# A change to a kernel

A Trainium2 kernel in Tile for eight cores. Each change is traced through the code before it is run; then its result is given, and at the end why.

## The inputs

From the reference program:

~~~python
D_MODEL = 2048
BATCH = 1
SEQ = 512
DEPTH = 1
HEAD_DIM = 128
N_HEADS = D_MODEL // HEAD_DIM
DIFF_HEADS = N_HEADS // 4
FOX_HEADS = (N_HEADS - DIFF_HEADS) // 2
SB_HEADS = N_HEADS - DIFF_HEADS - FOX_HEADS
DIFF_QK_DIM = HEAD_DIM // 2
FOX_W = FOX_HEADS * HEAD_DIM
SB_W = SB_HEADS * HEAD_DIM
DIFF_W = DIFF_HEADS * HEAD_DIM
DIFF_QK_W = DIFF_HEADS * 2 * DIFF_QK_DIM
MIX_W = FOX_W + SB_W + DIFF_W
SPLIT_SIZES = (FOX_W, FOX_W, FOX_W, FOX_W,
               SB_W, SB_W, SB_W, SB_W,
               DIFF_QK_W, DIFF_QK_W, DIFF_W, DIFF_W,
               FOX_HEADS)
VALUE_COLS = (False, False, True, False,
              False, False, True, False,
              False, False, True, False,
              False)
IN_W = sum(SPLIT_SIZES)
Q_BLOCK = 128
DEEPNORM_ALPHA = (2 * DEPTH) ** 0.25
DEEPNORM_BETA = (8 * DEPTH) ** -0.25
LN_EPS = 1e-5
SUBLN_EPS = 1e-5
NEG_INF = -1e30
kernel_name = "hybrid_fox_stickbreak_diffattn_deepnorm"
def setup_float32(seed: int = 0) -> dict:
    key = jax.random.key(0)
    ks = jax.random.split(key, 8)
    x = jax.random.normal(ks[0], (BATCH, SEQ, D_MODEL), jnp.float32)
    col_scale = jnp.concatenate([
        jnp.full((n,), DEEPNORM_BETA if is_v else 1.0, jnp.float32)
        for n, is_v in zip(SPLIT_SIZES, VALUE_COLS)])
    w_in = jax.random.normal(ks[1], (DEPTH, D_MODEL, IN_W), jnp.float32) * (D_MODEL ** -0.5) * col_scale
    b_f = jax.random.uniform(ks[2], (DEPTH, FOX_HEADS), jnp.float32, 1.0, 5.0)
    diff_lambda = 0.1 * jax.random.normal(ks[3], (DEPTH, 4, DIFF_QK_DIM), jnp.float32)
    diff_subln_g = 1.0 + 0.02 * jax.random.normal(ks[4], (DEPTH, HEAD_DIM), jnp.float32)
    w_out = jax.random.normal(ks[5], (DEPTH, MIX_W, D_MODEL), jnp.float32) * (MIX_W ** -0.5) * DEEPNORM_BETA
    ln_g = 1.0 + 0.02 * jax.random.normal(ks[6], (DEPTH, D_MODEL), jnp.float32)
    ln_b = 0.02 * jax.random.normal(ks[7], (DEPTH, D_MODEL), jnp.float32)
    return {"x": x, "w_in": w_in, "b_f": b_f, "diff_lambda": diff_lambda,
            "diff_subln_g": diff_subln_g, "w_out": w_out, "ln_g": ln_g, "ln_b": ln_b}
def setup_float32(seed=0):
    import zlib
    import numpy as np
    out = dict(_drawn_inputs(seed))
    spreads = {}
    factors = {'b_f': 26.68, 'diff_lambda': 8.0, 'diff_subln_g': 32.197, 'ln_g': 7.761, 'ln_b': 7.89}
    for name, (base, spread) in spreads.items():
        noise = np.random.default_rng([zlib.crc32(name.encode()), seed]).standard_normal(out[name].shape)
        drawn = base * np.exp(spread * noise) if base else spread * noise
        out[name] = __import__('jax').numpy.asarray(drawn.astype(out[name].dtype))
    for name, factor in factors.items():
        out[name] = (out[name] * factor).astype(out[name].dtype)
    return out
def setup_inputs():
    return {k: jnp.asarray(v).astype(jnp.bfloat16) for k, v in setup_float32(0).items()}
~~~

## The kernel

This version passes the check below.

~~~python
import math
import numpy as np
import concourse.bass as bass
from concourse import mybir
BF = mybir.dt.bfloat16
F32 = mybir.dt.float32
ALU = mybir.AluOpType
ACT = mybir.ActivationFunctionType
AX = mybir.AxisListType
GROUPS = [list(range(8))]
CORES = ("core_a", "core_b", "hbm")
BIG = 1e30
ALPHA = 2.0 ** 0.25
LAM_INIT = 0.8 - 0.6 * math.exp(0.0)
def input_shard_spec():
    return {
        "w_out": (None, None, CORES),
        "ln_g": (None, CORES),
        "ln_b": (None, CORES),
    }
def kernel(tc, ins, outs):
    nc = tc.nc
    out = outs[0]
    x = ins["x"][0]
    w_in = ins["w_in"][0]
    pid = nc.partition_id()
    kind_idx = (pid * 11) >> 5
    def within(v, hi):
        return nc.s_assert_within(v, 0, hi, skip_runtime_bounds_check_because="pid is in range(8)")
    slopes = nc.inline_tensor(
        np.array([[0, 0]] * 6 + [[2.0 ** -2, 2.0 ** -4], [2.0 ** -6, 2.0 ** -8]], dtype=np.float32), name="slopes")
    from contextlib import ExitStack
    with ExitStack() as es:
        cp = es.enter_context(tc.sbuf_pool(name="const", bufs=1))
        wk = es.enter_context(tc.sbuf_pool(name="work", bufs=3))
        pp = es.enter_context(tc.psum_pool(name="ps", bufs=8))
        def bank(dt=F32):
            return pp.tile([128, 512 if dt == F32 else 1024], dt, name="bank", tag="bank")
        wv = w_in.rearrange("(k p) c -> p k c", p=128)
        xv = x.rearrange("(a p) d -> p a d", p=128)
        xT = cp.tile([128, 16, 512], BF, name="xT")
        chunks = [(0, 2), (2, 4), (4, 8), (8, 12), (12, 16)]
        wg = cp.tile([128, 16, 258], BF, name="wg")
        wqk = cp.tile([128, 16, 2, 256], BF, name="wqk")
        wvv = cp.tile([128, 16, 256], BF, name="wvv")
        wo = cp.tile([128, 16, 256], BF, name="wo")
        xres = cp.tile([128, 4, 256], BF, name="xres")
        lng = cp.tile([128, 256], BF, name="lng")
        lnb = cp.tile([128, 256], BF, name="lnb")
        bfb = cp.tile([128, 2], BF, name="bfb")
        slp = cp.tile([128, 2], F32, name="slp")
        lpb = cp.tile([128, 4, 64], BF, name="lpb")
        sgb = cp.tile([128, 128], BF, name="sgb")
        base = pid * 256 + kind_idx * 2304
        step = 768 - (kind_idx >> 1) * 256
        cols = [within(base + step * s_ if s_ else base, 8192 - 256) for s_ in range(4)]
        p3 = pid & 3
        fcol = (p3 - ((p3 + 1) >> 2)) * 2
        def xload(k0, k1):
            nc.sync.dma_start_transpose(out=xT[:, k0:k1, :], in_=x[:, k0 * 128:k1 * 128])
        def wload(eng, k0, k1):
            ks = slice(k0, k1)
            for s_ in range(2):
                eng.dma_start(out=wqk[:, ks, s_, :], in_=wv[:, ks, bass.ds(cols[s_], 256)])
        xload(0, 2)
        xload(2, 4)
        wload(nc.scalar, 0, 2)
        xload(4, 8)
        wload(nc.scalar, 2, 4)
        xload(8, 12)
        wload(nc.scalar, 4, 8)
        xload(12, 16)
        wload(nc.scalar, 8, 12)
        wload(nc.scalar, 12, 16)
        nc.sync.dma_start(out=bfb[:], in_=ins["b_f"][0:1, bass.ds(within(fcol, 4), 2)].to_broadcast([128, 2]))
        nc.sync.dma_start(out=slp[:], in_=slopes[bass.ds(within(pid, 7), 1), :].to_broadcast([128, 2]))
        nc.sync.dma_start(out=lpb[:].rearrange("p a b -> p (a b)"), in_=ins["diff_lambda"].rearrange("o a b -> o (a b)").to_broadcast([128, 256]))
        nc.sync.dma_start(out=sgb[:], in_=ins["diff_subln_g"][0:1, :].to_broadcast([128, 128]))
        nc.sync.dma_start(out=wg[:, 0:8, 0:256], in_=wv[:, 0:8, bass.ds(cols[3], 256)])
        nc.sync.dma_start(out=wg[:, :, 256:258], in_=wv[:, :, bass.ds(within(fcol + 8192, 8196), 2)])
        nc.sync.dma_start(out=wg[:, 8:16, 0:256], in_=wv[:, 8:16, bass.ds(cols[3], 256)])
        nc.sync.dma_start(out=wvv[:, 0:8, :], in_=wv[:, 0:8, bass.ds(cols[2], 256)])
        nc.sync.dma_start(out=wvv[:, 8:16, :], in_=wv[:, 8:16, bass.ds(cols[2], 256)])
        nc.sync.dma_start(out=wo[:], in_=ins["w_out"][0].rearrange("(k p) c -> p k c", p=128))
        nc.sync.dma_start(out=xres[:], in_=xv[:, :, bass.ds(within(pid * 256, 1792), 256)])
        nc.sync.dma_start(out=lng[:], in_=ins["ln_g"][0:1, :].to_broadcast([128, 256]))
        nc.sync.dma_start(out=lnb[:], in_=ins["ln_b"][0:1, :].to_broadcast([128, 256]))
        ident = cp.tile([128, 128], BF, name="ident")
        identf = cp.tile([128, 128], F32, name="identf")
        nc.gpsimd.memset(identf[:], 1.0)
        nc.gpsimd.affine_select(out=identf[:], in_=identf[:], compare_op=ALU.is_equal, fill=0.0, base=0, pattern=[[-1, 128]], channel_multiplier=1)
        nc.vector.tensor_copy(ident[:], identf[:])
        mqk = cp.tile([128, 128], BF, name="mqk")
        nc.gpsimd.memset(mqk[:], 0.0)
        nc.gpsimd.affine_select(out=mqk[:], in_=mqk[:], compare_op=ALU.is_ge, fill=BIG, base=0, pattern=[[-1, 128]], channel_multiplier=1)
        m01 = cp.tile([128, 128], BF, name="m01")
        nc.gpsimd.memset(m01[:], 1.0)
        nc.gpsimd.affine_select(out=m01[:], in_=m01[:], compare_op=ALU.is_gt, fill=0.0, base=0, pattern=[[1, 128]], channel_multiplier=-1)
        ntri = cp.tile([128, 128], BF, name="ntri")
        nc.gpsimd.memset(ntri[:], -1.0)
        nc.gpsimd.affine_select(out=ntri[:], in_=ntri[:], compare_op=ALU.is_ge, fill=0.0, base=0, pattern=[[-1, 128]], channel_multiplier=1)
        nones = cp.tile([128, 128], BF, name="nones")
        nc.vector.memset(nones[:], -1.0)
        sel = cp.tile([2, 2, 128], F32, name="sel")
        nc.gpsimd.memset(sel[:], -1.0)
        nc.gpsimd.affine_select(out=sel[:], in_=sel[:], compare_op=ALU.is_equal, fill=0.0, base=0, pattern=[[-1, 2], [0, 128]], channel_multiplier=1)
        ones2 = cp.tile([2, 512], F32, name="ones2")
        nc.vector.memset(ones2[:], 1.0)
        zero = cp.tile([128, 512], BF, name="zero")
        nc.vector.memset(zero[:], 0.0)
        epsc = cp.tile([128, 1], F32, name="epsc")
        nc.vector.memset(epsc[:], 1e-5)
        it = cp.tile([128, 512], F32, name="it")
        nc.gpsimd.iota(it[:], pattern=[[1, 512]], base=0, channel_multiplier=0, allow_small_or_imprecise_dtypes=True)
        Bt = [cp.tile([128, 512], F32, name=f"Bt{h}") for h in range(2)]
        sg4 = cp.tile([128, 2, 128], F32, name="sg4")
        for h in range(2):
            nc.gpsimd.tensor_scalar(out=Bt[h][:], in0=it[:], scalar1=slp[:, h:h + 1], scalar2=-1.0, op0=ALU.mult, op1=ALU.mult)
            nc.gpsimd.affine_select(out=Bt[h][:, 384:512], in_=Bt[h][:, 384:512], compare_op=ALU.is_ge, fill=BIG, base=0, pattern=[[-1, 128]], channel_multiplier=1)
        for h in range(2):
            nc.gpsimd.tensor_scalar(out=sg4[:, h, :], in0=sgb[:], scalar1=1.0 - LAM_INIT, scalar2=None, op0=ALU.mult)
        mine = [cp.tile([128, 2, 128], BF, name=f"mine{j}") for j in range(4)]
        allo = [cp.tile([128, 8, 2, 128], BF, name=f"allo{j}") for j in range(4)]
        st = [cp.tile([128, 6], F32, name=f"st{j}") for j in range(4)]
        allst = [cp.tile([128, 8, 6], F32, name=f"allst{j}") for j in range(4)]
        fin = [cp.tile([128, 256], BF, name=f"fin{j}") for j in range(4)]
        allfin = [cp.tile([128, 8, 256], BF, name=f"allfin{j}") for j in range(4)]
        def arm(cc, kind, root):
            sems = cc.sems
            npd = 2 if kind == "diff" else 1
            qs = {"fox": -(128 ** -0.5), "sb": 128 ** -0.5, "diff": -(64 ** -0.5)}[kind]
            nc.scalar.preload_act_table_set("natural_log_exp_and_others")
            Bb = [wk.tile([128, 512], F32, name=f"B{h}", bufs=1) for h in range(2)] if kind == "fox" else Bt
            qT, kT = [], []
            for h in range(2):
                qT.append(wk.tile([128, 512], BF, name=f"qT{h}", bufs=1))
                kT.append(wk.tile([128, 512], BF, name=f"kT{h}", bufs=1))
                nc.scalar.mul(qT[h][:], qk[0, h][:], qs)
                nc.vector.tensor_copy(kT[h][:], qk[1, h][:])
            if kind == "diff":
                pr = wk.tile([128, 2, 64], F32, name="pr", bufs=1)
                lpv = lpb[:].rearrange("p (a b) d -> p a b d", b=2)
                nc.vector.tensor_mul(pr[:], lpv[:, :, 0, :], lpv[:, :, 1, :])
                ls = wk.tile([128, 2], F32, name="ls", bufs=1)
                nc.vector.tensor_reduce(out=ls[:], in_=pr[:], axis=AX.X, op=ALU.add)
                nc.scalar.activation(ls[:], ls[:], ACT.Exp)
                nlam = wk.tile([128, 1], F32, name="nlam", bufs=1)
                nc.vector.tensor_scalar(out=nlam[:], in0=ls[:, 0:1], scalar1=ls[:, 1:2], scalar2=-1.0, op0=ALU.subtract, op1=ALU.mult)
                nc.vector.tensor_scalar(out=nlam[:], in0=nlam[:], scalar1=-LAM_INIT, scalar2=None, op0=ALU.add)
            ng = 258 if kind == "fox" else 256
            gsb = wk.tile([128, 4, 258], F32, name="gsb", bufs=1)
            def gproj(a):
                ps = bank()
                for k in range(16):
                    nc.tensor.matmul(ps[:, 0:ng], xT[:, k, a * 128:(a + 1) * 128], wg[:, k, 0:ng], start=k == 0, stop=k == 15)
                    if k < 15:
                        yield
                if a % 2 == 0:
                    nc.scalar.copy(gsb[:, a, 0:ng], ps[:, 0:ng])
                else:
                    nc.vector.tensor_copy(gsb[:, a, 0:ng], ps[:, 0:ng])
                nc.gpsimd.tensor_scalar(out=gc[:, a, :], in0=gsb[:, a, 0:256], scalar1=-40.0, scalar2=None, op0=ALU.max)
            gs = wk.tile([128, 4, 256], F32, name="gs", bufs=1)
            gc = wk.tile([128, 4, 256], F32, name="gc", bufs=1)
            def silu(a):
                nc.scalar.activation(gc[:, a, :], gc[:, a, :], ACT.Exp, scale=-1.0)
                nc.scalar.activation(gc[:, a, :], gc[:, a, :], ACT.Ln, bias=1.0)
                nc.scalar.activation(gc[:, a, :], gc[:, a, :], ACT.Exp, scale=-1.0)
                nc.gpsimd.tensor_mul(gs[:, a, :], gc[:, a, :], gsb[:, a, 0:256])
                if kind == "diff":
                    nc.gpsimd.tensor_mul(gs[:, a, :], gs[:, a, :], sg4[:].rearrange("p c d -> p (c d)"))
            vs = wk.tile([128, 4, 256], BF, name="vs", bufs=1)
            def vproj(a):
                ps = bank()
                for k in range(16):
                    nc.tensor.matmul(ps[:, 0:256], xT[:, k, a * 128:(a + 1) * 128], wvv[:, k, :], start=k == 0, stop=k == 15)
                    if k < 15:
                        yield
                nc.vector.tensor_copy(vs[:, a, :], ps[:, 0:256])
            Y = {}
            def out1(i):
                y = bank()
                for c in range(8):
                    for h in range(2):
                        nc.tensor.matmul(y[:, 0:256], allo[i][:, c, h, :], wo[:, 2 * c + h, :], start=c + h == 0, stop=c + h == 8)
                        if c + h < 8:
                            yield
                t = wk.tile([128, 256], F32, name="t", bufs=4)
                nc.vector.scalar_tensor_tensor(out=t[:], in0=xres[:, i, :], scalar=ALPHA, in1=y[:, 0:256], op0=ALU.mult, op1=ALU.add)
                nc.vector.bn_stats(st[i][:], t[:])
                inc = cc.remote_dma_broadcast_einops(allst[i][:], st[i][:], remote_sem=sems[4 + i], repeat="R p f -> S p R f")
                cc.wait_inc(sems[4 + i], inc, acquire=[allst[i][:]])
                Y[i] = t
            if kind == "fox":
                fills = [gproj(0), gproj(1), vproj(0), gproj(2), vproj(1), gproj(3), vproj(2), vproj(3)]
            elif kind == "diff":
                fills = [gproj(0), vproj(0), gproj(1), vproj(1), gproj(2), gproj(3), vproj(2), vproj(3)]
            else:
                fills = [gproj(0), vproj(0), gproj(1), vproj(1), gproj(2), vproj(2), gproj(3), vproj(3)]
            fills += [out1(i) for i in range(4)]
            sent = set()
            def fill(n):
                while n and fills and not (len(fills) <= 4 and 4 - len(fills) not in sent):
                    n -= 1
                    try:
                        next(fills[0])
                    except StopIteration:
                        fills.pop(0)
            def out2(i):
                t = Y[i]
                ag = wk.tile([128, 2], F32, name="ag", bufs=4)
                nc.vector.bn_aggr(ag[:], allst[i][:].rearrange("p a b -> p (a b)"))
                rs = wk.tile([128, 1], F32, name="rs", bufs=4)
                nc.scalar.activation(rs[:], ag[:, 1:2], ACT.Ln, bias=epsc[:])
                nc.scalar.activation(rs[:], rs[:], ACT.Exp, scale=-0.5)
                nc.vector.scalar_tensor_tensor(out=t[:], in0=t[:], scalar=ag[:, 0:1], in1=lng[:], op0=ALU.subtract, op1=ALU.mult)
                nc.vector.scalar_tensor_tensor(out=fin[i][:], in0=t[:], scalar=rs[:], in1=lnb[:], op0=ALU.mult, op1=ALU.add)
                w = 4 if root else 256
                if root:
                    nc.scalar.dma_start(out=out[0, i * 128:(i + 1) * 128, 0:256], in_=fin[i][:])
                inc = cc.remote_dma_broadcast_einops(allfin[i][:, :, 0:w], fin[i][:, 0:w], remote_sem=sems[8 + i], repeat="R p f -> S p R f")
                cc.wait_inc(sems[8 + i], inc, acquire=[allfin[i][:]])
                if root:
                    nc.sync.dma_start(out=out[0, i * 128:(i + 1) * 128, 256:2048].rearrange("p (r f) -> p r f", r=7), in_=allfin[i][:, 1:8, :])
            U = {}
            def Smm(u):
                h, i = u % 2, u // 2
                n = 128 * (i + 1)
                qsl = slice(i * 128, (i + 1) * 128)
                if kind == "sb":
                    z = bank()
                    for kb in range(i + 1):
                        nc.tensor.matmul(z[:, kb * 128:(kb + 1) * 128], kT[h][:, kb * 128:(kb + 1) * 128], qT[h][:, qsl], start=True, stop=True, skip_group_check=True)
                    U[u] = z
                    return
                U[u] = []
                for c in range(npd):
                    dsl = slice(c * 64, (c + 1) * 64) if kind == "diff" else slice(0, 128)
                    s = bank()
                    nc.tensor.matmul(s[:, 0:n], qT[h][dsl, qsl], kT[h][dsl, 0:n], start=True, stop=kind == "diff", skip_group_check=True)
                    if kind == "fox":
                        nc.tensor.matmul(s[:, n - 128:n], ident[:], mqk[:], start=False, stop=True, skip_group_check=True)
                    U[u].append(s)
            def Ssoft(u):
                h, i = u % 2, u // 2
                n = 128 * (i + 1)
                if kind == "sb":
                    z = U[u]
                    e = wk.tile([128, 512], F32, name="L", bufs=4)
                    nc.vector.tensor_scalar(out=e[:, 0:n], in0=z[:, 0:n], scalar1=40.0, scalar2=None, op0=ALU.min)
                    nc.scalar.activation(e[:, 0:n], e[:, 0:n], ACT.Exp)
                    nc.scalar.activation(e[:, 0:n], e[:, 0:n], ACT.Ln, bias=1.0)
                    U[u] = (z, e)
                    return
                Ps = []
                den = wk.tile([128, 2], F32, name="den", bufs=8)
                for c, s in enumerate(U[u]):
                    L = wk.tile([128, 512], F32, name="L", bufs=4)
                    mn = wk.tile([128, 1], F32, name="mn", bufs=4)
                    nc.vector.tensor_tensor_reduce(L[:, 0:n], s[:, 0:n], Bb[h][:, 512 - n:512] if kind == "diff" else Bb[h][:, 0:n], 1.0, 3.0e38, ALU.add, ALU.min, mn[:])
                    P = wk.tile([128, 512], BF, name="P", bufs=8)
                    nc.scalar.activation(P[:, 0:n], L[:, 0:n], ACT.Exp, bias=mn[:], scale=-1.0, accum_out=den[:, c:c + 1])
                    Ps.append(P)
                U[u] = (Ps, den)
            def M(u):
                h, i = u % 2, u // 2
                n = 128 * (i + 1)
                if kind == "sb":
                    z, e = U[u]
                    sp = wk.tile([128, 512], BF, name="spb", bufs=4)
                    nc.vector.tensor_max(sp[:, 0:n], z[:, 0:n], e[:, 0:n])
                    nc.vector.tensor_mul(sp[:, n - 128:n], sp[:, n - 128:n], m01[:])
                    U[u] = (z, sp)
                    return
                Ps, den = U[u]
                rd = wk.tile([128, 2], F32, name=f"rd{u}", bufs=1)
                nc.vector.reciprocal(rd[:, 0:1], den[:, npd - 1:npd])
                A = Ps[0]
                if kind == "diff":
                    e2 = wk.tile([128, 1], F32, name=f"e2{u}", bufs=1)
                    nc.vector.scalar_tensor_tensor(out=e2[:], in0=den[:, 0:1], scalar=1e-5, in1=den[:, 0:1], op0=ALU.mult, op1=ALU.mult)
                    r1 = wk.tile([128, 1], F32, name="r1", bufs=4)
                    nc.vector.scalar_tensor_tensor(out=r1[:], in0=rd[:, 0:1], scalar=nlam[:], in1=den[:, 0:1], op0=ALU.mult, op1=ALU.mult)
                    A = wk.tile([128, 128], BF, name="dg", bufs=4)
                    nc.vector.tensor_scalar(out=A[:], in0=ident[:], scalar1=r1[:], scalar2=None, op0=ALU.mult)
                    A = (Ps, A)
                U[u] = (A, e2 if kind == "diff" else rd)
            def T(u):
                h, i = u % 2, u // 2
                n = 128 * (i + 1)
                pt = wk.tile([128, 512], BF, name="pt", bufs=8)
                if kind == "sb":
                    z, sp = U[u]
                    nc.tensor.matmul(z[:, 0:n], ntri[:], sp[:, 0:n], start=False, stop=i == 0, skip_group_check=True)
                    for k2 in range(1, i + 1):
                        for kb in range(k2):
                            nc.tensor.matmul(z[:, kb * 128:(kb + 1) * 128], nones[:], sp[:, k2 * 128:(k2 + 1) * 128], start=False, stop=k2 == i, skip_group_check=True)
                    nc.scalar.activation(pt[:, 0:n], z[:, 0:n], ACT.Exp)
                    nc.gpsimd.tensor_mul(pt[:, n - 128:n], pt[:, n - 128:n], m01[:])
                    U[u] = (pt, None)
                    return
                A, rd = U[u]
                tp = bank(F32 if kind == "diff" else BF)
                for kb in range(i + 1):
                    ks = slice(kb * 128, (kb + 1) * 128)
                    if kind == "diff":
                        (P0, P1), dg = A
                        nc.tensor.matmul(tp[:, ks], P0[:, ks], ident[:], start=True, stop=False, skip_group_check=True)
                        nc.tensor.matmul(tp[:, ks], P1[:, ks], dg[:], start=False, stop=True, skip_group_check=True)
                    else:
                        nc.tensor.transpose(tp[:, ks], A[:, ks], ident[:])
                if kind == "diff" and h == 0:
                    nc.vector.tensor_copy(pt[:, 0:n], tp[:, 0:n])
                else:
                    nc.scalar.copy(pt[:, 0:n], tp[:, 0:n])
                U[u] = (pt, rd)
            OG = {}
            def PV(i):
                op = bank()
                for h in range(2):
                    pt, rd = U[2 * i + h]
                    for kb in range(i + 1):
                        nc.tensor.matmul(op[:, h * 128:(h + 1) * 128], pt[:, kb * 128:(kb + 1) * 128], vs[:, kb, h * 128:(h + 1) * 128], start=kb == 0, stop=kb == i, skip_group_check=True)
                OG[i] = op
            def R(i):
                op = OG[i]
                ss = None
                if kind == "diff":
                    sq = wk.tile([128, 256], F32, name="sq")
                    ss = wk.tile([128, 2], F32, name="ss", bufs=4)
                    for h in range(2):
                        nc.scalar.activation(sq[:, h * 128:(h + 1) * 128], op[:, h * 128:(h + 1) * 128], ACT.Square, accum_out=ss[:, h:h + 1])
                    for h in range(2):
                        nc.scalar.activation(ss[:, h:h + 1], ss[:, h:h + 1], ACT.Ln, scale=1.0 / 128, bias=U[2 * i + h][1][:])
                    nc.scalar.activation(ss[:], ss[:], ACT.Exp, scale=-0.5)
                OG[i] = (op, ss)
            def G(i):
                op, ss = OG[i]
                og = wk.tile([128, 256], BF, name="og")
                if kind == "sb":
                    nc.vector.tensor_mul(og[:], op[:, 0:256], gs[:, i, :])
                for h in range(2):
                    hs = slice(h * 128, (h + 1) * 128)
                    rd = U[2 * i + h][1]
                    if kind == "fox":
                        nc.vector.scalar_tensor_tensor(out=og[:, hs], in0=op[:, hs], scalar=rd[:, 0:1], in1=gs[:, i, hs], op0=ALU.mult, op1=ALU.mult)
                    elif kind == "diff":
                        nc.vector.scalar_tensor_tensor(out=og[:, hs], in0=op[:, hs], scalar=ss[:, h:h + 1], in1=gs[:, i, hs], op0=ALU.mult, op1=ALU.mult)
                OG[i] = og
            def O(i):
                og = OG[i]
                tp = bank(BF)
                for h in range(2):
                    nc.tensor.transpose(tp[:, h * 128:(h + 1) * 128], og[:, h * 128:(h + 1) * 128], ident[:])
                if kind == "diff":
                    nc.vector.tensor_copy(mine[i][:].rearrange("p a b -> p (a b)"), tp[:, 0:256])
                else:
                    nc.scalar.copy(mine[i][:].rearrange("p a b -> p (a b)"), tp[:, 0:256])
                inc = cc.remote_dma_broadcast_einops(allo[i][:].rearrange("p r a b -> p r (a b)"), mine[i][:].rearrange("p a b -> p (a b)"), remote_sem=sems[i], repeat="R p f -> S p R f")
                cc.wait_inc(sems[i], inc, acquire=[allo[i][:]])
                sent.add(i)
            F = {}
            if kind == "fox":
                crow = wk.tile([2, 512], F32, name="crow", bufs=1)
            def FA(a):
                uf = wk.tile([128, 2], F32, name="uf", bufs=2)
                nc.vector.scalar_tensor_tensor(out=uf[:], in0=gsb[:, a, 256:258], scalar=-1.0, in1=bfb[:], op0=ALU.mult, op1=ALU.subtract)
                au = wk.tile([128, 2], F32, name="au", bufs=2)
                nc.vector.tensor_scalar(out=au[:], in0=uf[:], scalar1=40.0, scalar2=None, op0=ALU.min)
                nc.scalar.activation(au[:], au[:], ACT.Exp)
                nc.scalar.activation(au[:], au[:], ACT.Ln, bias=1.0)
                spf = wk.tile([128, 2], F32, name="spf", bufs=2)
                nc.vector.tensor_max(spf[:], uf[:], au[:])
                F[a] = spf
            def FB(a):
                rps = bank()
                nc.tensor.transpose(rps[0:2, 0:128], F[a][:], identf[:])
                cs = slice(a * 128, (a + 1) * 128)
                nc.vector.tensor_tensor_scan(out=crow[:, cs], data0=ones2[:, 0:128], data1=rps[0:2, 0:128], initial=crow[:, a * 128 - 1:a * 128] if a else 0.0, op0=ALU.mult, op1=ALU.add)
            def FC(a):
                bps = bank()
                cs = slice(a * 128, (a + 1) * 128)
                for h in range(2):
                    nc.tensor.matmul(bps[:, h * 128:(h + 1) * 128], sel[:, h, :], crow[:, cs], start=True, stop=True, skip_group_check=True)
                for h in range(2):
                    nc.scalar.copy(Bb[h][:, cs], bps[:, h * 128:(h + 1) * 128])
            if kind == "fox":
                fill(16)
                FA(0)
                fill(8)
                FB(0)
                fill(6)
                FC(0)
            else:
                fill(10)
            ml = 2 if kind == "diff" else 1
            nf = {"fox": 14, "sb": 14, "diff": [11, 12, 13, 14, 16, 17, 17, 18]}[kind]
            ns = {2: 0, 4: 1, 6: 2, 8: 3}
            for t in range(8 if kind == "diff" else ml + 11):
                if t < 8:
                    Smm(t)
                    if kind == "diff":
                        Ssoft(t)
                if t >= ml + 4 and (t - ml) % 2 == 0:
                    G((t - ml - 4) // 2)
                if ml <= t < 8 + ml:
                    M(t - ml)
                if ml + 1 <= t < ml + 9:
                    T(t - ml - 1)
                pi = t - ml - 3
                pi = pi // 2 if pi >= 0 and pi % 2 == 0 and pi < 8 else None
                gi = t - ml - 4
                gi = gi // 2 if gi >= 0 and gi % 2 == 0 else None
                if pi is not None:
                    PV(pi)
                n = (nf[t] if kind == "diff" else nf) if t < 8 else min(8, max(0, 16 * (len(fills) - (4 if t < 10 else 3))))
                n0 = n * 5 // 8
                fa = (t + 1) // 2 if kind == "fox" and t in (1, 3, 5) else 0
                if fa:
                    FA(fa)
                fill(n0)
                if gi is not None and kind != "diff":
                    O(gi)
                if t < 8 and kind != "diff":
                    Ssoft(t)
                if fa:
                    FB(fa)
                if pi is not None:
                    R(pi)
                if t in ns and t < 8:
                    silu(ns[t])
                fill(n - n0)
                if fa:
                    FC(fa)
                if gi is not None and kind == "diff":
                    O(gi)
                if t == 8:
                    silu(3)
            if kind == "diff":
                G(1)
                M(6)
                T(5)
                silu(3)
                fill(4)
                O(1)
                M(7)
                T(6)
                fill(4)
                T(7)
                PV(2)
                R(2)
                G(2)
                fill(6)
                PV(3)
                R(3)
                O(2)
                G(3)
                fill(10)
                O(3)
            def done(i):
                while len(fills) > 3 - i:
                    fill(1)
            done(0)
            out2(0)
            done(1)
            done(2)
            out2(1)
            done(3)
            out2(2)
            out2(3)
        warm = bank()
        for _ in range(8):
            nc.tensor.matmul(warm[:], zero[:, 0:128], zero[:], start=True, stop=True)
        qk = {(s_, h): bank() for h in range(2) for s_ in range(2)}
        for k in range(16):
            for (s_, h), t in qk.items():
                nc.tensor.matmul(t[:], wqk[:, k, s_, h * 128:(h + 1) * 128], xT[:, k, :], start=k == 0, stop=k == 15)
        shared = [t[:] for t in allo + allst + allfin]
        with tc.collective(replica_groups=GROUPS, shared_outs=shared, sems=12) as cc:
            for idx in tc.Switch(kind_idx + ((pid + 7) >> 3), 4):
                with tc.manual_schedule(engines={mybir.EngineType.PE, mybir.EngineType.Activation, mybir.EngineType.DVE}):
                    arm(cc, ("fox", "fox", "sb", "diff")[idx], idx == 0)
~~~

## The check

Each version is built for the chip and then run in the instruction-level simulator with its race detector on. The run must end, and the outputs must be finite and agree with the reference within bounds. A version can fail by a data race, a semaphore race, a deadlock, NaN or inf, wrong values, a read of memory that it has not written, or a refusal by the build. The simulator fills memory that was never written with NaN and refuses most reads of bytes that still belong to an earlier tile. Tile gives a tile its slot at its first write; tiles of one tag take their slots in the order in which the code first writes them, while other ready work may be reordered; a deadlock over slots is found when the kernel is built.

## Change 1, to the kernel above

~~~diff
--- before.py
+++ after.py
@@ -399,7 +399,7 @@
             for t in range(8 if kind == "diff" else ml + 11):
                 if t < 8:
                     Smm(t)
-                    if kind == "diff":
+                    if True:
                         Ssoft(t)
                 if t >= ml + 4 and (t - ml) % 2 == 0:
                     G((t - ml - 4) // 2)
@@ -421,7 +421,7 @@
                 fill(n0)
                 if gi is not None and kind != "diff":
                     O(gi)
-                if t < 8 and kind != "diff":
+                if False:
                     Ssoft(t)
                 if fa:
                     FB(fa)
~~~

### Trace

1. Hunk 1: `if kind == "diff":` before `Ssoft(t)` becomes `if True:`, so all arms issue it right after `Smm(t)`. Hunk 2: `if t < 8 and kind != "diff":` becomes `if False:`, removing the later call. It moves tags `L`, `mn`, `den`, `P`, reads of the `bank` tile from `Smm`, and reads of `Bb`. No shape, `bufs`, semaphore or index changes.

2. Count of calls. Diff: one call before and after, at the same place. Fox and sb: `ml = 1`, so t runs 0..11, and `if t < 8:` gives eight calls, u = 0..7, as before. `silu`, `FB` and `R` follow the removed call unguarded by it.

3. Does fox read `Bb` before it is written? `Ssoft(u)` reads `Bb[h][:, 0:n]`, n = 128*(u//2+1). t=0 and 1 need columns 0:128, which `FC(0)` writes before the loop. `fa` is 1, 2, 3 at t = 1, 3, 5, and `FC(fa)` closes those trips. t=2 needs `FC(1)` (end of t=1), t=4 needs `FC(2)` (t=3), t=6 needs `FC(3)` (t=5). t=7 reads 0:512, all written. At t=1, `FC(1)` writes 128:256 while `Ssoft(1)` reads 0:128. Every byte has its writer in an earlier trip.

4. Is the state in `U` in the right form? At t=1 in sb: `Smm(1)` sets `U[1] = z`, `Ssoft(1)` makes it `(z, e)`, and `M(0)` unpacks `U[0]`, made a pair at t=0. At t=2, `M(1)` gives `(z, sp)` and `T(0)` uses the `sp` of t=1. At t=8, `M(7)` finds `U[7]` from t=7. In fox `M(t-1)` finds `(Ps, den)`. Each unit keeps the order Smm, Ssoft, M, T.

5. Can `manual_schedule` ordering on PE, Activation and DVE now cycle? On DVE, `Ssoft(t)` stands before `G` and `M(t-1)`, and it waits for `Smm(t)`. A cycle would need `Smm(t)` to lack a bank that only that later `G`, `M` or `T` frees. Live banks in code order, sb, at `Smm(5)`: z3 (until `T(3)`), z4, z5, op0 (`PV(0)` at t=4, `G(0)` at t=5), and one unfinished projection, since `fill` advances only `fills[0]`. That is 5 of 8. At `Smm(7)`: z5, z6, z7, op1, one fill, again 5. The four `qk` banks are read by the `qT`/`kT` copies at the arm's start, and `warm` has no reader. Fox frees `s` inside `Ssoft`, now sooner, so it holds fewer; `rps` and `bps` are short-lived. Code order is itself a workable schedule, so no ring forms.

6. Do the SBUF tags hold? In sb, `e` (tag `L`, 4 slots) lives until `M(u)` at t=u+1. Now `e(t)` is written before `M(t-1)` reads `e(t-1)`, so two are live where one was; two fit in four. In fox `L` and `mn` finish inside `Ssoft`. `den` and `P` have 8 slots for 8 units. No space is added.

7. Does the sb bank see a clash? `Ssoft(t)` reads z(t) on DVE; the next PE write to it is `T(t)` at t+2, after `M(t)` reads both z and e. The Trainium skill says two engines on one bank and quadrant at once raise a collision; Tile's dependency tracking orders the pair on the same tile. The written bits depend on matmul order within each tile, which is unchanged.

8. Do remote waits interact? Fox spends 16+8+6+14*7 = 128 steps by the end of t=6, exactly eight projections of 16. At t=7 `fill` enters `out1(0)`, whose matmuls need `allo[0]`; `O(0)` ran at t=5, so `sent` holds 0. `Ssoft(7)` formerly came after that fill and now precedes it, gaining no dependence on remote data. In sb, 10+112 = 122 steps stay inside the projections until t=8. Issue order of `O`, `out1` and `out2` relative to one another, and the `sems` increments, stay put.

9. Arithmetic: the operands, engines and dtypes of `Ssoft` are unchanged, and the ACT functions are still Exp and Ln. Only timing moves: `T`'s evacuation on ACT queues behind the earlier softmax.

10. Forecast: no fault found. The riskiest access is fox's earlier read of `Bb[h][:, 0:n]`, closed by `FC(fa)` at t = 1, 3, 5; the riskiest wait is `Smm(t)` for a bank, closed by the count of 5 of 8. A pass is expected.

Verdict before the run: it passes the check (chance of passing: 95 in 100).

### Result

The version deadlocked.

~~~text
concourse.bass_interp.DeadlockException: Deadlock detected!
Tile bank_1692 (needed by I-1693, InstMatmult from kernel.py::233) is waiting for a slot of tag 'bank' (without tag= or offset=, a tile's tag is its name) of pool 'ps' (bufs=8); all of that tag's slots are held by bank_1609, bank_1648, bank_1667, bank_1675, bank_225, bank_226, bank_227, bank_228.
If the tiles on a line above must be live at the same time, raise bufs= for their tag or give some of them another tag.
Core 0, ins I-1694, InstMatmult from kernel.py::233 deadlocked waiting for instruction I-1693, InstMatmult from kernel.py::233 to start in instruction I-1694
Core 0, ins I-1695, InstMatmult from kernel.py::233 deadlocked waiting for instruction I-1694, InstMatmult from kernel.py::233 to start in instruction I-1695
Core 0, ins I-1698, InstTensorScalarPtr from kernel.py::250 deadlocked waiting for instruction I-1693, InstMatmult from kernel.py::233 to complete in instruction I-1698
Core 0, ins I-1698, InstTensorScalarPtr from kernel.py::250 deadlocked waiting for instruction I-1695, InstMatmult from kernel.py::233 to complete in instruction I-1698
Core 0, ins I-1698, InstTensorScalarPtr from kernel.py::250 deadlocked waiting for instruction 
~~~

## Trying a fix

The message names line 233, the sb scores in `Smm`, and line 250, the min in `Ssoft`. Its eight holders include bank_225 to bank_228, consecutive names matching the four `qk` banks, so the arm has four banks. Counting names from bank_1609 makes the rest z5, z6 (1648), op1 (1667) and gproj(3) (1675, 6+6 steps done in t=6); bank_1692 is z7. `T(5)` stands behind `Smm(7)` on PE, so op1 must go, through `G(1)`. Hunk 1 put `Ssoft(7)` before `G(1)` on DVE: I-1698 waits for I-1693, which waits for `G(1)`. The last line is cut. A repair must run `G` before `Ssoft`; moving that block keeps the softmax beside `Smm`, where a ninth bank does not exist. The same move serves t=5.

~~~diff
--- before.py
+++ after.py
@@ -398,10 +398,10 @@
             ns = {2: 0, 4: 1, 6: 2, 8: 3}
             for t in range(8 if kind == "diff" else ml + 11):
+                if t >= ml + 4 and (t - ml) % 2 == 0:
+                    G((t - ml - 4) // 2)
                 if t < 8:
                     Smm(t)
                     if True:
                         Ssoft(t)
-                if t >= ml + 4 and (t - ml) % 2 == 0:
-                    G((t - ml - 4) // 2)
                 if ml <= t < 8 + ml:
                     M(t - ml)
~~~

`G(1)` needs only `PV(1)` of t=6 and `silu(1)` of t=4, so op1 is released before DVE reaches `Ssoft(7)`, and z7 makes four of four. At t=5 z3, z4, z5 and op0 fit; at t=6 z4, z5, z6 and vproj(2) fit. Fox releases its scores in `Ssoft`. The diff arm also gets `G(0)` earlier, after its `R(0)`. The remaining risk is a tight slot elsewhere with four banks; the counts show none. Chance of passing: 90 in 100.

The patched version passed the check.

The run confirms that with `G` ahead of `Ssoft` all arms build and agree with the reference; it does not test the slot counts singly, and the patched version was not run on a chip. The patch cures the fault for the check and keeps `Ssoft` right behind `Smm`. It gives up only starting `Ssoft(t)` on DVE before that trip's `G`. It also moves `G(0)` in the diff arm, which the fault did not need. The try's "A repair must run `G` before `Ssoft`" is too strict: by the same count, four more steps of `fill` before `Smm(7)` would finish gproj(3) and free its bank for z7. That was not run.

## Why change 1 failed

On an engine kept in order, an instruction that waits, directly or through another engine, for a slot's new tile may not stand ahead of the only one that can free a slot for it. The rule comes from Tile's slots, which pass on only after all accessors of the old tile, and from `manual_schedule`, which keeps DVE in order. In the first kernel `G(1)` stood before `Ssoft(7)` on DVE, so op1 was released while PE waited at `Smm(7)`.

On a chip. The build stops while the instructions are being ordered, so no program exists and nothing reaches a chip.

On a chip. The build stops while the instructions are being ordered, so no program exists and nothing reaches a chip.

The trace in hindsight. Step 5 failed. It says that the four `qk` banks "are read by the `qT`/`kT` copies at the arm's start" and takes them as free from there. It never checked that the `Switch` has other arms reading the same tiles. Its "5 of 8" at `Smm(7)` was the right list against the wrong capacity: five tiles for four slots.

"Code order is itself a workable schedule" is also false with that capacity, because `Smm(7)` and `Ssoft(7)` precede `G(1)` there. `qk = {...: bank() ...}` outside the `Switch`, with `bufs=8` and its readers in the arms, hinted at the smaller capacity before the run, and the order of the calls in the loop showed the rest. The patched version changes only that order, and it passes.

At `Smm(5)` the step counted an unfinished projection, but 10+5*14 = 80 is exactly five finished ones, so t=5 can get through and t=7 cannot. Step 10 rests on the count against eight slots. Step 9's "Only timing moves" overlooks that a move on an ordered DVE queue can put the line that frees a slot behind a wait.

To carry over. When a consumer moves earlier on a manually ordered engine, check whether its producer needs a slot that only a later instruction on that same engine frees. Count a tile made before a `Switch` and read in its arms as held through every arm.
